# A change to a kernel

A Trainium2 kernel in raw Bass. Each change is traced through the code before it is run; then its result is given, and at the end why.

## The inputs

From the reference program:

~~~python
D_MODEL = 1024
BATCH = 1
SEQ = 512
DEPTH = 2
CHUNK = 64
HEAD_DIM = 64
ATT_HEADS = 6
ATT_WIDTH = ATT_HEADS * HEAD_DIM
ATT_LEFT_CHUNKS = 8
ATT_BAND = (ATT_LEFT_CHUNKS + 1) * CHUNK
REL_CLIP = 128
CONV_WIDTH = D_MODEL // 4
CONV_KERNEL = 31
RET_HEADS = 6
RET_WIDTH = RET_HEADS * HEAD_DIM
D_MIX = ATT_WIDTH + CONV_WIDTH + RET_WIDTH
D_IN = 3 * ATT_WIDTH + 2 * CONV_WIDTH + 4 * RET_WIDTH
SPLITS = (ATT_WIDTH, 2 * ATT_WIDTH, 3 * ATT_WIDTH,
          3 * ATT_WIDTH + 2 * CONV_WIDTH,
          3 * ATT_WIDTH + 2 * CONV_WIDTH + RET_WIDTH,
          3 * ATT_WIDTH + 2 * CONV_WIDTH + 2 * RET_WIDTH,
          3 * ATT_WIDTH + 2 * CONV_WIDTH + 3 * RET_WIDTH)
D_FF = 4 * D_MODEL
ROPE_BASE = 10000.0
EPS = 1e-6
NEG_INF = -1e30
DEPTH_2 = 1
ATTN_PATTERNS = ((128, 1), (512, 4), (2048, 16))
N_PATTERNS = 3
HEADS_PER_PATTERN = 4
N_ATTN_HEADS = N_PATTERNS * HEADS_PER_PATTERN
ATTN_WIDTH = N_ATTN_HEADS * HEAD_DIM
Q_BLOCK = 128
REL_BUCKETS = 32
def setup_inputs(seed=0):
    out = dict(first_inputs(seed))
    for name, value in second_inputs(seed + 1).items():
        if name != "x":
            out[name + "_2"] = value
    return out
def setup_inputs(seed=0):
    import zlib
    import numpy as np
    out = dict(_drawn_inputs(seed))
    spreads = {}
    factors = {'norm_mlp_pre': 3.026,
     'norm_mlp_post': 3.213,
     'conv_ln_g': 3.414,
     'conv_ln_b': 3.704,
     'ffn1_norm_2': 8.0,
     'mix_norm_2': 8.0,
     'ssm_a_re_2': 64.0,
     'ssm_a_im_2': 58.008,
     'ssm_log_dt_2': 64.0,
     'ssm_b_re_2': 64.0,
     'ssm_b_im_2': 64.0,
     'ssm_c_re_2': 64.0,
     'ssm_c_im_2': 64.0,
     'rel_table_2': 2.776,
     'mem_norm_2': 8.0,
     'ffn2_norm_2': 24.754,
     'final_norm_2': 8.006}
    for name, (base, spread) in spreads.items():
        noise = np.random.default_rng([zlib.crc32(name.encode()), seed]).standard_normal(out[name].shape)
        drawn = base * np.exp(spread * noise) if base else spread * noise
        out[name] = __import__('jax').numpy.asarray(drawn.astype(out[name].dtype))
    for name, factor in factors.items():
        out[name] = (out[name] * factor).astype(out[name].dtype)
    return out
~~~

## The kernel

This version passes the check below. Parts that the changes do not touch are left out, as marked.

~~~python
from contextlib import ExitStack
import concourse.bass as bass
import numpy as np
from concourse import mybir
F32 = mybir.dt.float32
F32R = mybir.dt.float32r
I32 = mybir.dt.int32
ALU = mybir.AluOpType
ACT = mybir.ActivationFunctionType
AX_X = mybir.AxisListType.X
P = 128
SEQ = 512
TOKT = SEQ // P
DM = 1024
KD = DM // P
DEPTH = 2
HD = 64
# ... lines 18 to 36 left out
SSM_W = 512
SSM_G = 16
SSM_N = 64
STILES = SSM_W // SSM_G * SSM_N // P
# ... lines 41 to 50 left out
WCOLS = 256
# ... lines 52 to 54 left out
class Piece:
    def __init__(self, rows, cols, w, kt, kind, src="", group=None, narrow=False):
        self.rows, self.cols, self.w, self.kt, self.kind, self.src = rows, cols, w, kt, kind, src
        self.group, self.narrow = group, narrow
def number(*parts):
# ... lines 60 to 68 left out
        b.tiles = b.w // P if b.kind == "feat" else (MEMT if b.src == "w_kv" else TOKT)
# ... lines 70 to 80 left out
    for b in pieces:
        b.t0 = sum(groups[:b.g])
        b.bank = 0 if b.narrow else 2 * (b.g % 2)
        if b.first:
            banks = [b.bank + (m if b.kind == "feat" else m // 2) for m in range(b.tiles)]
            b.need = [last_tile[q] for q in banks]
            for m, q in enumerate(banks):
                last_tile[q] = b.t0 + m + 1
# ... lines 89 to 100 left out
ONCE = Turn()
def layer_pieces():
    out = []
    a = ATT_W
    def feat(c0, c1):
        for c in range(c0, c1, WCOLS):
            out.append(Piece(0, c, min(WCOLS, c1 - c), KD, "feat", "w_in"))
    def tok(c0, c1):
        for c in range(c0, c1, WCOLS):
            out.append(Piece(0, c, min(WCOLS, c1 - c), KD, "tok", "w_in"))
    feat(3 * a, 3 * a + 2 * CONV_W)
    feat(0, 2 * a)
    tok(2 * a, 3 * a)
    r = 3 * a + 2 * CONV_W
    feat(r, r + 2 * RET_W)
    tok(r + 2 * RET_W, r + 3 * RET_W)
    feat(r + 3 * RET_W, r + 4 * RET_W)
    for c in range(0, DM, WCOLS):
        out.append(Piece(0, c, WCOLS, KD, "feat", "w_out"))
    for half in range(2):
        for j in range(8):
            out.append(Piece(0, half * 2048 + j * WCOLS, WCOLS, KD, "feat", "w_up"))
        for j in range(4):
            for kb in range(2):
                out.append(Piece(half * 2048 + kb * KB, j * WCOLS, WCOLS, KD, "feat", "w_down",
# ... lines 126 to 128 left out
def third_pieces():
    out, start = [], {}
    def ffn(name):
        start[name + "_up"] = len(out)
        for j in range(F2 // WCOLS):
            for c in (0, F2):
                out.append(Piece(0, c + j * WCOLS, WCOLS, KD, "feat", name + "_in"))
        start[name + "_down"] = len(out)
        for j in range(DM // WCOLS):
            k0 = 0
            for kt in FFN_PARTS:
                out.append(Piece(k0 * P, j * WCOLS, WCOLS, kt, "feat", name + "_down", group=(name, j)))
# ... lines 141 to 143 left out
    for c in range(0, 512, WCOLS):
        out.append(Piece(0, c, WCOLS, KD, "feat", "w_kv"))
    start["mv"] = len(out)
    for c in range(512, 1024, WCOLS):
        out.append(Piece(0, c, WCOLS, KD, "tok", "w_kv"))
    col = 0
    for name, width, kind in (("u", SSM_W, "feat"), ("q", A2, "feat"), ("k", A2, "feat"), ("v", A2, "tok"),
# ... lines 151 to 157 stand in the diff
        for c in range(0, DM, WCOLS):
            out.append(Piece(0, col + g * DM + c, WCOLS, KD, "feat", "w_in2", narrow=narrow))
    start["glu"] = len(out)
    for c in range(0, DM, WCOLS):
        out.append(Piece(0, DM + c, WCOLS, 4, "feat", "w_glu"))
        out.append(Piece(0, c, WCOLS, 4, "feat", "w_glu"))
    start["attn_up"] = len(out)
    for c in range(0, DM, WCOLS):
        out.append(Piece(0, c, WCOLS, 2, "feat", "w_attn_up"))
    start["xattn_up"] = len(out)
    for c in range(0, DM, WCOLS):
        out.append(Piece(0, c, WCOLS, 4, "feat", "w_xattn_up"))
    start["w_out2"] = len(out)
    for c in range(0, DM, WCOLS):
        out.append(Piece(0, c, WCOLS, KD, "feat", "w_out2"))
    ffn("ffn2")
    return out, start
def build(nc, ins, outs):
    A = ins
    third_part, AT2 = third_pieces()
    plan = number(*(layer_pieces() for _ in range(DEPTH)), third_part)
    n1 = (len(plan) - len(third_part)) // DEPTH
    plan2 = plan[DEPTH * n1:]
    with ExitStack() as ctx:
# ... lines 182 to 190 left out
        h_hi = at("h_hi", [P, KD, SEQ], F32R, 64)
        h_lo = at("h_lo", [P, KD, SEQ], F32R, 80)
# ... lines 193 to 195 left out
        CZ = OZ + 16
        ident = at("ident_sb", [P, P], F32, CZ)
# ... lines 198 to 200 left out
        rs = at("rs", [P, SEQ], F32, CZ + 2)
        pars = [at("par_sb", [P, 128], F32, CZ + 4), at("par_b", [P, 128], F32, CZ + 7)]
        tiny = at("tiny", [P, 64], F32, CZ + 4.5)
        inverse = tiny[:, 32:32 + TOKT]
# ... lines 205 to 208 left out
        av = at("av", [P, TOKT, ATT_W], F32, FZ + 12)
        rv = at("rv", [P, TOKT, RET_W], F32, FZ + 18)
# ... lines 211 to 238 left out
        s_ps = [ctx.enter_context(nc.psum_tensor(f"score{i}", [P, SEQ], F32)) for i in range(2)]
        t_ps = ctx.enter_context(nc.psum_tensor("turned", [P, SEQ], F32))
        o_ps = ctx.enter_context(nc.psum_tensor("mixed", [P, SEQ], F32))
# ... lines 242 to 251 left out
        S = {n: sem(n) for n in names}
# ... lines 253 to 265 left out
        def round_block(act, n, t=ONCE):
# ... lines 267 to 273 left out
            act.activation(w_hi[:, b.slot, 0:size], w_raw[:, b.slot, 0:size], ACT.Copy).then_inc(S["w_rounded"], 1)
# ... lines 275 to 282 left out
        def product(pe, b, hi, lo, t=ONCE, ready=None, k0=None, width=SEQ, tokens=None, between=None, halfway=None, tile_ready=None, each=None):
            tokens = tokens or (lambda m: lambda a: a[:, m * P:(m + 1) * P])
            pe.wait_ge(S["w_rest"], t.n(b.n + 1))
            k0 = b.k0 if k0 is None else k0
            wh, wl = view(w_hi, b), view(w_lo, b)
            for m in range(b.tiles):
                if b.first and b.need[m]:
                    pe.wait_ge(S["g_free"], t.t(b.need[m]))
                for k in range(b.kt):
                    if ready is not None and m == 0:
                        pe.wait_ge(S["h_ready"], ready + k + 1)
                    if tile_ready is not None and m == 0:
                        pe.wait_ge(tile_ready[0], tile_ready[1] + k0 + k + 1)
                    if b.kind == "feat":
                        c = slice(m * P, (m + 1) * P)
                        dst = bank[b.bank + m][:, 0:width]
                        h, r = tile_in(hi, k0 + k), tile_in(lo, k0 + k)
                        trio = ((wh[:, k, c], h), (wh[:, k, c], r), (wl[:, k, c], h))
                    else:
                        pick = tokens(m)
                        dst = bank[b.bank + m // 2][:, (m % 2) * 256:(m % 2) * 256 + b.w]
                        h, r = pick(hi[:, k, :]), pick(lo[:, k, :])
                        trio = ((h, wh[:, k, :]), (h, wl[:, k, :]), (r, wh[:, k, :]))
                    for j, (lhs, rhs) in enumerate(trio):
                        mm = pe.matmul(dst, lhs, rhs, start=b.first and k == 0 and j == 0,
                                       stop=b.last and k == b.kt - 1 and j == 2)
                    if halfway and k == b.kt // 2 - 1:
                        halfway(m)
                    if each and k < b.kt - 1:
                        each(m, k)
                mm.then_inc(S["units"], 1)
                if each:
                    each(m, b.kt - 1)
                if between:
                    between(m)
        def tile_in(a, k):
            return a[k] if isinstance(a, list) else a[:, k, :]
        def partial(pe, b, hi, lo, ks, ready=None):
# ... lines 321 to 323 left out
            for k in ks:
                if ready is not None:
                    pe.wait_ge(S["h_ready"], ready + k + 1)
                for m in range(b.tiles):
# ... lines 328 to 333 left out
                    mm = pe.matmul(dst, wl[:, k, c], hi[:, k, :], start=False, stop=k == b.kt - 1)
                    if k == b.kt - 1:
                        mm.then_inc(S["units"], 1)
# ... lines 337 to 340 left out
        def norm_squares(act, i, src, sq, wait=None, tiles=range(KD)):
            for k in tiles:
                if wait is not None:
                    act.wait_ge(wait[0], wait[1] + k + 1)
                act.activation(sq[:, k, :], src[:, k, :], ACT.Square).then_inc(S["squares"], 1)
        def norm_add(pe, i, sq, k, n=SEQ):
            pe.wait_ge(S["squares"], KD * (i - 1) + k + 1)
            mm = pe.matmul(o_ps[:, 0:n], ones[:], sq[:, k, :], start=k == 0, stop=k == KD - 1)
            if k == KD - 1:
                mm.then_inc(S["norm_sum"], 1)
# ... lines 351 to 365 left out
        def norm_turn(pe, lay):
            pe.wait_ge(S["rs_ready"], 1 + 4 * lay)
            for q in range(TOKT):
                mm = pe.matmul(o_ps[:, q:q + 1], rs[0:1, P * q:P * q + P], ones[0:1, 0:1], start=True, stop=True)
            mm.then_inc(S["norm_turned"], 1)
        def log_and_exp(act):
            act.preload_act_table_set("natural_log_exp_and_others")
        def norm_rooted(act, i, n=SEQ):
            act.wait_ge(S["norm_sum"], i)
            act.activation(rs[:, 0:n], o_ps[:, 0:n], ACT.Ln, scale=1.0 / DM, bias=eps_c[:, 0:1]).then_inc(S["norm_log"], 1)
            act.wait_ge(S["norm_log"], i)
            act.activation(rs[:, 0:n], rs[:, 0:n], ACT.Exp, scale=-0.5).then_inc(S["rs_ready"], 1)
        def norm_turned(dve, lay):
            dve.wait_ge(S["norm_turned"], lay + 1)
            dve.tensor_scalar(inverse, o_ps[:, 0:TOKT], 1.0, None, ALU.mult).then_inc(S["norm_inv"], 1)
        def norm_scale(dve, i, k, src, dst, gain, n=SEQ):
# ... lines 382 to 385 left out
        def split_hi(act, j, src, wait_sem, wait_base, hi=h_hi):
            for k in range(KD):
                act.wait_ge(wait_sem, wait_base + k + 1)
                act.activation(hi[:, k, :], src[:, k, :], ACT.Copy).then_inc(S["norm_hi"], 1)
# ... lines 390 to 397 left out
        def raw_hi(act, k, gain):
            act.activation(h_hi[:, k, :], x_sb[:, k, :], ACT.Copy, scale=gain[:, k:k + 1]).then_inc(S["norm_hi"], 1)
# ... lines 400 to 421 left out
        def opening(pe, pair, i, sq, ready, order=OPENING, turned=None):
            waited = 0
            for at in order:
# ... lines 425 to 429 left out
                else:
# ... lines 431 to 437 left out
                    for m in range(b.tiles):
# ... lines 439 to 444 left out
                        mm = pe.matmul(dst, wl[:, k, c], h_hi[:, k, :], start=False, stop=k == KD - 1)
                        if k == KD - 1:
                            mm.then_inc(S["units"], 1)
# ... lines 448 to 471 left out
            return 2 * b.tiles if b.kind == "feat" else b.tiles
# ... lines 473 to 491 left out
        def begin_sync(sp):
# ... lines 493 to 499 left out
            sp.dma_start(ident[:], A["c_ident"]).then_inc(consts_in, 16)
# ... lines 501 to 506 left out
            for dst, src in ((head_ones, "c_head_ones"), (swap, "c_swap")):
                sp.dma_start(dst[:], A[src]).then_inc(more_consts_in, 16)
# ... lines 509 to 547 left out
        def layer_tensor(pe, lay):
# ... lines 549 to 551 left out
            def layer_norm_mean(j):
                mat, tiles, _ = LN[j]
                for q, m in enumerate(tiles):
                    mm = pe.matmul(t_ps[:], mat[:], out_sb[:, m, :], start=q == 0, stop=q == len(tiles) - 1)
                mm.then_inc(S["ln_mean"], 1)
            def layer_norm_var(j):
                mat, tiles, _ = LN[j]
                pe.wait_ge(S["ln_sq_s"], cnt("ln_sq_s", sum(len(LN[q][1]) for q in range(j + 1))))
                for q, m in enumerate(tiles):
                    mm = pe.matmul(t_ps[:], mat[:], sq_tile(m), start=q == 0, stop=q == len(tiles) - 1)
# ... lines 562 to 574 left out
            def turn(s):
# ... lines 576 to 581 left out
                for j in range(q + 1):
                    mm = pe.transpose(t_ps[:, P * j:P * j + P], probs[:, s % 4, P * j:P * j + P], ident[:])
                mm.then_inc(S["turned_ps"], 1)
            def mix(s):
# ... lines 586 to 590 left out
                for j in range(q + 1):
                    mm = pe.matmul(o_ps[r, P * q:P * q + P], av[:, j, HD * h:HD * h + HD],
# ... lines 593 to 651 left out
            def pair_var(j):
                pe.wait_ge(S["ln_sq_s"], cnt("ln_sq_s", 2 + j))
                for q in range(TOKT):
                    mm = pe.matmul(t_ps[:, 2 * q:2 * q + 2], ret_sq[:, j - 1, P * q:P * q + P],
                                   head_ones[:, 0:P:HD], start=True, stop=True)
                mm.then_inc(S["ln_var"], 1)
            def pair_spread(j):
                pe.wait_ge(S["ret_inv"], cnt("ret_inv", j))
                for q in range(TOKT):
                    for head in range(2):
                        one = pair_inverse[:, 2 * q + head:2 * q + head + 1].broadcast_to([P, HD])
                        mm = pe.matmul(t_ps[HD * head:HD * head + HD, P * q:P * q + P], one, ident[:],
# ... lines 664 to 758 left out
        def layer_scalar(act, lay):
# ... lines 760 to 767 left out
            def evacuate(b, dst):
                for m in range(b.tiles):
                    act.wait_ge(S["units"], b.u0 + (m + 1 if b.kind == "feat" else m // 2 * 2 + 2))
                    if b.kind == "feat":
                        act.activation(dst(m), tile_of(b, m), ACT.Copy).then_inc(S["g_free"], 1)
                    else:
                        act.activation(dst(m), tile_of(b, m), ACT.Copy, scale=inverse[:, m:m + 1]).then_inc(S["g_free"], 1)
# ... lines 775 to 780 left out
            def layer_norm_root(j):
                act.wait_ge(S["ln_var"], cnt("ln_var", j + 1))
                to, src = (pair_inverse, t_ps[:, 0:2 * TOKT]) if j else (conv_rs, t_ps[:])
                act.activation(to, src, ACT.Ln, scale=1.0 / LN[j][2], bias=eps_c[:, 0:1]).then_inc(S["ln_root"], 1)
                act.wait_ge(S["ln_root"], cnt("ln_root", j + 1))
                act.activation(to, to, ACT.Exp, scale=-0.5).then_inc(S["ret_inv" if j else "conv_inv"], 1)
            def evacuate_one(b, m, dst):
                act.wait_ge(S["units"], b.u0 + (m + 1 if b.kind == "feat" else m // 2 * 2 + 2))
                if b.kind == "feat":
                    act.activation(dst, tile_of(b, m), ACT.Copy).then_inc(S["g_free"], 1)
                else:
                    act.activation(dst, tile_of(b, m), ACT.Copy, scale=inverse[:, m:m + 1]).then_inc(S["g_free"], 1)
            def softmax(i):
# ... lines 794 to 799 left out
                if 2 <= i <= N_ATT + 1:
# ... lines 801 to 805 left out
                    act.activation(probs_t[:, p % 2, 0:P * (q + 1)], t_ps[:, 0:P * (q + 1)],
                                   ACT.Copy).then_inc(S["turned"], 1)
                if i >= 3 and (i - 2) % (2 * TOKT) == 0:
                    pair = (i - 2) // (2 * TOKT)
                    act.wait_ge(S["mixed_ps"], cnt("mixed_ps", 2 * TOKT * pair))
                    act.activation(out_sb[:, pair - 1, :], o_ps[:], ACT.Copy).then_inc(S["att_out"], 1)
            round_block(act, plan1[1].n + 2)
            for m in range(2):
                act.wait_ge(S["g_free"], plan1[1].t0 + m + 1)
# ... lines 815 to 853 left out
            def split_mixed(k):
                act.activation(h_hi[:, k, :], out_sb[:, k, :], ACT.Copy).then_inc(S["norm_hi"], 1)
            act.wait_ge(S["act_own"], cnt("act_own", 2))
            act.wait_ge(S["att_out"], cnt("att_out", 3))
            for p in range(PAIRS):
                act.wait_ge(S["ret_mix"], cnt("ret_mix", 2 * TOKT * (p + 1)))
                act.activation(out_sb[:, 5 + p, :], ret_bank[p][:], ACT.Copy).then_inc(S["ret_out"], 1)
# ... lines 861 to 872 left out
            for b in plan1[W_OUT:W_OUT + 4]:
                for m in range(2):
# ... lines 875 to 877 left out
                    act.activation(out_sb[:, k, :], tile_of(b, m), ACT.Copy).then_inc(S["g_free"], 1)
# ... lines 879 to 882 left out
            def squared(b, i, t, half):
                j = b.i - UP[half]
                for m in range(2):
                    act.wait_ge(S["g_free"], t.t(b.t0 + m + 1))
                    act.activation(tt[:, 2 * j + m, :], tt[:, 2 * j + m, :], ACT.Square).then_inc(S["f_sq"], 1)
                for m in range(2):
                    act.wait_ge(S["f_sq"], cnt("f_sq", 16 * half + i * 4 + (2 * j + m + 1)))
                    act.activation(f_hi[:, i * 4 + (2 * j + m), :], tt[:, 2 * j + m, :],
                                   ACT.Copy).then_inc(S["f_hi_s"], 1)
# ... lines 892 to 900 left out
            act.wait_ge(S["g_free"], plan1[DOWN[0]].t0)
            with act.Fori(0, 2) as i:
                t = Turn(i, dn=4, du=8, dt=4)
                for b in plan1[DOWN[0]:DOWN[0] + 4]:
                    if b.last:
                        for m in range(2):
                            act.wait_ge(S["units"], t.u(b.u0 + m + 1))
                            act.activation(out_sb[:, i * 4 + (b.i - DOWN[0]) // 2 * 2 + m, :],
                                           tile_of(b, m), ACT.Copy).then_inc(S["g_free"], 1)
# ... lines 910 to 920 left out
                    norm_squares(act, N0 + 3, out_sb, sq_f, wait=(S["g_free"], last_down), tiles=(k, k + 1))
            norm_squares(act, N0 + 3, out_sb, sq_f, wait=(S["g_free"], last_down), tiles=(KD - 2, KD - 1))
            norm_rooted(act, N0 + 3)
            split_x(act, N0 + 4, sq_f, next_gain, (S["x_done"], cnt("x_done", KD)))
        def layer_vector(dve, lay, step):
# ... lines 926 to 934 left out
            for b, dst in ((plan1[0], ca[:, :, PAD:PAD + SEQ]), (plan1[1], cg)):
                for m in range(2):
                    dve.wait_ge(S["units"], b.u0 + m + 1)
                    dve.tensor_tensor(dst[:, m, :], tile_of(b, m), rs[:], ALU.mult).then_inc(S["g_free"], 1)
# ... lines 939 to 970 left out
            def pair_scale(j):
# ... lines 972 to 974 left out
                dve.tensor_tensor(tile, tile, t_ps[:], ALU.mult).then_inc(S["ret_scaled"], 1)
# ... lines 976 to 1031 left out
            for s, (h, j) in enumerate(rsteps):
                size = SEQ - P * j
                if h == 4 and j == 0:
                    dve.wait_ge(S["ret_mix"], cnt("ret_mix", 2 * TOKT))
# ... lines 1036 to 1069 left out
            def activated(b, i, t, half):
                j = b.i - UP[half]
                dve.wait_ge(S["g_free"], t.t(b.t0))
# ... lines 1073 to 1116 left out
        v2 = at("v2", [P, TOKT, A2], F32, FZ + 48)
# ... lines 1118 to 1123 left out
        bc = at("bc", [P, 4, STILES * SSM_G], F32, FZ + 60)
        bbar = at("bbar", [P, 4, STILES * SSM_G], F32, FZ + 64)
# ... lines 1126 to 1133 left out
        x_kept = nc.dram_tensor("x_kept", [P, KD, SEQ], F32, kind="Internal").ap()
        state = at("state", [P, 2, 2, SEQ], F32, 48)
        z_sin = at("z_sin", [P, 2, 2, SEQ], F32, 56)
        sp_ = at("state_par", [P, 24, STILES], F32, CZ + 5.5)
# ... lines 1138 to 1149 left out
        gates_kept = nc.dram_tensor("gates_kept", [2, P, KD, SEQ], F32, kind="Internal").ap()
# ... lines 1151 to 1153 left out
        keep1 = [rs[:], spare_bc[:]]
        keep2 = [rs[:], spare_x[:, 0, :], spare_x[:, 1, :], spare_end[:]]
        glu_b_t, glu_a_t = [rs[:], spare_end[:]], [spare_x[:, 0, :], spare_x[:, 1, :]]
# ... lines 1157 to 1168 left out
        gate1 = [q2[:, j, :] for j in (1, 3, 5)] + [k2[:, j, :] for j in range(1, 6)]
        gate2_t = at("gate2_t", [P, KD, SEQ], F32, FZ + 60)
        gate2 = [gate2_t[:, j, :] for j in range(KD)]
        mix_sq = at("mix_sq", [P, KD, SEQ], F32, FZ + 60)
        gains2 = {n: par2[:, 8 * i:8 * i + 8] for i, n in enumerate(("ffn1", "mem", "mix", "ffn2", "final"))}
        a_re, a_im, log_dt = (par2[:, 40 + 16 * i:56 + 16 * i] for i in range(3))
# ... lines 1175 to 1181 stand in the diff
                  "g2_hi", "g2_s", "final_s", "stored"]
        S.update({n: sem(n) for n in names2})
        n_up, n_down = F2T, F2T - 2
        first_q = AT2["q"]
# ... lines 1186 to 1199 stand in the diff
        NX = len(xsteps)
        LATER = 2 * PATTERNS * TOKT
        N_ALL = NX + N2
        YS_AT = NX + 8
        spill = [S[f"spill{q}"] for q in range(4)]
# ... lines 1205 to 1207 left out
        for n in range(N_ALL + 3):
            steps_at.setdefault(beats[n * len(beats) // (N_ALL + 3)], []).append(n)
# ... lines 1210 to 1217 left out
        def third_sync(sp):
# ... lines 1219 to 1233 left out
            sp.wait_ge(S["g_free"], plan2[AT2["mk"]].t0)
            sp.dma_start(x_kept, x_sb[:]).then_inc(S["x_kept_s"], 16)
            def keep(b, m):
# ... lines 1237 to 1239 left out
                sp.wait_ge(S["g_free"], b.t0 + m + 1)
# ... lines 1241 to 1243 left out
            for b in plan2[AT2["gate1"]:AT2["gate0"]]:
# ... lines 1245 to 1250 left out
                if b.i == AT2["gate2"]:
                    sp.wait_ge(S["y_s"], 4)
# ... lines 1253 to 1278 left out
        def third_tensor(pe):
            cnt = counts(DEPTH)
            N0 = 1 + 4 * DEPTH
            def ffn(name, g_base, i0, sq, ready):
                up, down = AT2[name + "_up"], AT2[name + "_down"]
                opening(pe, plan2[up:up + 2], i0, sq, ready)
                with pe.Fori(0, 10) as i:
                    for b in plan2[up + 2:up + 4]:
                        product(pe, b, h_hi, h_lo, Turn(i, dn=2, du=4, dt=4))
                for i in range(2):
                    for b in plan2[down:down + 8]:
                        product(pe, b, g_hi, g_lo, Turn(i, dn=8, du=16, dt=4),
# ... lines 1291 to 1293 left out
                            for k in range(KD):
                                norm_add(pe, N0 + 1, mem_t, k, MEM)
            ffn("ffn1", 0, N0, sq_f, cnt("h_ready", 0))
            for b in plan2[AT2["mk"]:AT2["u"]]:
                product(pe, b, m_hi, m_lo, ready=cnt("h_ready", KD) if b.i == AT2["mk"] else None, width=MEM)
                if b.i == AT2["mk"]:
# ... lines 1300 to 1309 stand in the diff
            def scan_in(s):
                pe.wait_ge(S["bt_s"], s + 1)
                if s:
                    pe.wait_ge(S["bu_read"], s)
                for j in range(2):
                    mm = pe.matmul(s_ps[j][:], b_turned[:, s % 2, P * j:P * j + P], u_sb[:, s // 4, :],
                                   start=True, stop=True)
                mm.then_inc(S["bu_ps"], 1)
            def scan_out(s):
                pe.wait_ge(S["real_s"], s + 1)
                pe.wait_ge(S["state_s"], s + 1)
                if s % 4 == 0:
                    pe.wait_ge(S["y_read"], s // 4) if s else pe.wait_ge(S["norm_log"], N0 + 2)
                for j in range(2):
                    mm = pe.matmul(o_ps[:], c_mat[:, s % 4, j, :], state[:, s % 2, j, :],
                                   start=s % 4 == 0 and j == 0, stop=s % 4 == 3 and j == 1)
                mm.then_inc(S["y_ps"], 1)
            turn_b(0)
            pe.wait_ge(S["g_free"], plan2[AT2["q"]].t0)
            for b in plan2[AT2["q"]:AT2["gate2"]]:
                def between(m):
                    s = slot_of(b, m)
                    if s is not None:
                        scan_in(s)
                        if s >= 2:
# ... lines 1335 to 1343 stand in the diff
            def score_free(n):
                if n == 0:
                    pe.wait_ge(S["bu_read"], STILES)
                elif n >= 2 + NX:
                    pe.wait_ge(S["s2_bias"], n - 1 - NX)
                elif n >= 2:
# ... lines 1350 to 1363 left out
            def turn2(n):
# ... lines 1365 to 1371 left out
                else:
                    pe.wait_ge(S["bt_s"], STILES)
                for j in range(size // P):
                    mm = pe.transpose(t_ps[:, P * j:P * j + P], row2[:, n % 3, P * j:P * j + P], ident[:])
                mm.then_inc(S["s2_turn_ps"], 1)
            def mix_x(n):
                h, i = xsteps[n]
                pe.wait_ge(S["s2_turn"], n + 1)
                if i == 0:
                    if h == 0:
                        pe.wait_ge(S["y_read"], 4)
                    elif h == 1:
                        pe.wait_ge(S["g_free"], plan2[AT2["gate2"]].t0)
                    else:
                        pe.wait_ge(S["yx_s"], h - 1)
                for j in range(MEMT):
                    mm = pe.matmul(mix2_bank[h % 2][:, P * i:P * i + P], mv[:, j, P * h:P * h + P],
                                   row2_t[:, n % 2, P * j:P * j + P], start=j == 0, stop=j == MEMT - 1)
                mm.then_inc(S["s2_mix"], 1)
            def mix2(s):
# ... lines 1392 to 1394 left out
                hg = s // TOKT
# ... lines 1396 to 1443 left out
        def third_gpsimd(pool):
            cnt = counts(DEPTH)
            N0 = 1 + 4 * DEPTH
            def silu_by_root(base):
                with pool.Fori(0, 11) as i:
                    for m in range(2):
                        pool.wait_ge(S["silu"], base + i * 2 + (m + 1))
                        pool.tensor_tensor(swi[:, m, :], swi[:, m, :], rs[:], ALU.mult).then_inc(S["silu_r"], 1)
# ... lines 1452 to 1459 left out
            pool.wait_ge(S["bbar_s"], 3)
            def mats(s):
                b = s % 4
                if s >= 4:
                    pool.wait_ge(S["turned_b"], s - 3)
                    pool.wait_ge(S["y_ps"], s - 3)
# ... lines 1466 to 1480 left out
            def sines(s):
                pool.wait_ge(S["scanned"], 2 * s + 2)
                if s >= 2:
                    pool.wait_ge(S["state_s"], s - 1)
# ... lines 1485 to 1504 left out
            pool.wait_ge(S["z_sin_s"], 2 * STILES)
# ... lines 1506 to 1525 left out
        def third_scalar(act):
# ... lines 1527 to 1529 left out
            def evacuate(b, dst, func=ACT.Copy, scale=1.0, width=SEQ, m0=0):
                for m in range(b.tiles):
                    act.wait_ge(S["units"], b.u0 + (m + 1 if b.kind == "feat" else m // 2 * 2 + 2))
                    act.activation(dst(m), tile_of(b, m, width), func, scale=scale).then_inc(S["g_free"], 1)
            def ffn(name, i0):
                up, down = AT2[name + "_up"], AT2[name + "_down"]
                summed = plan2[down].t0
                def gate(b, i, t):
                    for m in range(2):
                        act.wait_ge(S["g_free"], t.t(b.t0 + m + 1))
                        act.activation(swi[:, m, :], swi[:, m, :], ACT.Silu).then_inc(S["silu"], 1)
                def round_gated(b, i, t):
                    for m in range(2):
                        act.wait_ge(S["g_free"], t.t(b.t0 + m + 1))
                        act.activation(g_hi[:, i * 2 + m, :], swi[:, 2 + m, :], ACT.Copy).then_inc(S["g2_hi"], 1)
# ... lines 1545 to 1563 left out
                                norm_squares(act, N0 + 4, x_sb, out_sb, wait=(S["g_free"], summed), tiles=(k, k + 1))
                            if name == "ffn1" and b.i == down + 4 * q + 1 and k >= 0:
                                act.wait_ge(S["h_ready"], cnt("h_ready", 2 * KD))
                                norm_squares(act, N0 + 2, x_sb, x2_sq, wait=(S["g_free"], summed), tiles=(k, k + 1))
# ... lines 1568 to 1577 left out
            norm_squares(act, N0 + 2, x_sb, x2_sq, wait=(S["g_free"], plan2[AT2["ffn1_down"]].t0), tiles=(KD - 2, KD - 1))
            norm_rooted(act, N0 + 2)
            act.wait_ge(S["g_free"], plan2[AT2["mk"]].t0)
            for b in plan2[AT2["mk"]:AT2["u"]]:
                if b.kind == "feat":
# ... lines 1583 to 1589 left out
            act.wait_ge(S["coef_t"], 1)
            act.activation(sp_[:, 2, :], sp_[:, 1, :], ACT.Exp).then_inc(S["coef_a"], 1)
            act.wait_ge(S["coef_t"], 2)
# ... lines 1593 to 1609 left out
            def copy_b(s):
                act.wait_ge(S["turned_b"], s + 1)
                if s >= 2:
                    act.wait_ge(S["bu_ps"], s - 1)
                act.activation(b_turned[:, s % 2, :], t_ps[:, 0:2 * P], ACT.Copy).then_inc(S["bt_s"], 1)
            copy_b(0)
            waves(0)
            due = None
            for b in plan2[AT2["q"]:AT2["gate2"]]:
                for m in range(b.tiles):
# ... lines 1620 to 1625 stand in the diff
                        to, t = (q2, 2 * (b.i - AT2["q"]) + m) if b.i < AT2["k"] else (k2, 2 * (b.i - AT2["k"]) + m)
# ... lines 1627 to 1634 stand in the diff
                        t = 2 * (b.i - AT2["gate1"]) + m
                        dst = keep1[t % 2]
                        if t >= 2:
                            act.wait_ge(spill[t % 2], 16 * (t // 2))
                        else:
                            act.wait_ge(S["bbar_s"], 2)
                    act.activation(dst, src, ACT.Copy).then_inc(S["g_free"], 1)
                    s = slot_of(b, m)
                    if s is not None and s + 1 < STILES:
# ... lines 1644 to 1646 left out
            def copy_turned(n):
# ... lines 1648 to 1651 left out
                act.activation(row2_t[:, n % 2, 0:size], t_ps[:, 0:size], ACT.Copy).then_inc(S["s2_turn"], 1)
            def copy_mixed(hg):
                g = hg % PATTERNS
                act.wait_ge(S["s2_mix"], NX + TOKT * (hg + 1))
# ... lines 1656 to 1658 left out
                for dst, src in ((pv, mix2_bank[hg % 2]), (mb, bank[3])):
                    d, s_ = dst[:, hg // PATTERNS % 2, g, :], src[:]
                    if r > 1:
                        d, s_ = d.rearrange("p (m r) -> p m r", r=r), s_.rearrange("p (r m) -> p m r", r=r)
                    act.activation(d, s_, ACT.Copy).then_inc(S["s2_out"], 1)
# ... lines 1664 to 1668 left out
            def softmax2(n):
# ... lines 1670 to 1676 left out
                elif n < N_ALL:
# ... lines 1678 to 1682 left out
                group, left = divmod(n - 2, TOKT)
                if left == 0 and 1 <= group <= XH:
                    h = group - 1
                    act.wait_ge(S["s2_mix"], TOKT * (h + 1))
                    act.activation(yx[:, h, :], mix2_bank[h % 2][:], ACT.Copy).then_inc(S["yx_s"], 1)
# ... lines 1688 to 1692 left out
                if YS_AT <= n < YS_AT + 4:
                    act.wait_ge(S["s2_mix"], NX)
                    act.activation(ys_hi[:, n - YS_AT, :], u_sb[:, n - YS_AT, :],
                                   ACT.Copy).then_inc(S["ys_hi_s"], 1)
            for b in plan2[AT2["gate2"]:AT2["glu"]]:
                for m in range(2):
# ... lines 1699 to 1703 left out
                    if b.i < AT2["gate0"]:
                        if t == 0:
                            act.wait_ge(spill[0], spill_base[0])
                        if t == 1:
                            act.wait_ge(S["state_s"], STILES)
# ... lines 1709 to 1714 left out
                    act.activation(dst, tile_of(b, m), ACT.Copy).then_inc(S["g_free"], 1)
                round_block(act, b.n + 2)
                if b.i == AT2["gate2"]:
                    for a in range(4):
                        act.wait_ge(S["y_s"], a + 1)
                        act.activation(u_sb[:, a, :], u_sb[:, a, :], ACT.Gelu_apprx_tanh).then_inc(S["gelu_s"], 1)
                    log_and_exp(act)
                    act.wait_ge(S["gelu_s"], 4)
            for q in range(4):
                act.wait_ge(spill[q], spill_base[q] + 32)
            for b in plan2[AT2["glu"]:AT2["attn_up"]]:
# ... lines 1726 to 1732 left out
                    act.activation(dst, tile_of(b, m), func).then_inc(S["g_free"], 1)
                round_block(act, b.n + 2)
                if p == 0 and j == 1:
                    weights_of(SLOTS - 1)
                    act.wait_ge(S["g_free"], plan2[AT2["glu"] + 1].t0)
                    for tile in glu_b_t + total:
                        act.activation(tile, tile, ACT.Sigmoid).then_inc(S["sig"], 1)
                if p == 1 and j == 1:
                    act.wait_ge(S["s2_mix"], N_ALL)
                    act.wait_ge(S["yx_s"], XH)
                    for k in range(4):
                        act.activation(yx_hi[:, k, :], yx[:, k, :], ACT.Copy).then_inc(S["y_hi_s"], 1)
# ... lines 1745 to 1748 left out
                if p == 3 and j == 1:
                    act.wait_ge(S["ya_s"], SLOTS)
                    for k in range(2):
                        act.activation(ya_hi[:, k, :], ya[:, k, :], ACT.Copy).then_inc(S["y_hi_s"], 1)
# ... lines 1753 to 1759 left out
            for b in plan2[AT2["xattn_up"]:AT2["w_out2"]]:
                round_block(act, b.n + 2)
                for m in range(2):
                    t = 2 * (b.i - AT2["xattn_up"]) + m
                    act.wait_ge(S["merged"], t + 1)
                    act.activation(mg_hi[:, t, :], total[t], ACT.Copy).then_inc(S["mg_hi_s"], 1)
# ... lines 1766 to 1770 left out
            norm_squares(act, N0 + 4, x_sb, out_sb, wait=(S["g_free"], plan2[AT2["ffn2_down"]].t0), tiles=(KD - 2, KD - 1))
            norm_rooted(act, N0 + 4)
        def third_vector(dve, step):
# ... lines 1774 to 1776 left out
            def ffn(name, g_base, i0):
                up, down = AT2[name + "_up"], AT2[name + "_down"]
                def by_root(b, i, t):
                    dve.wait_ge(S["g_free"], t.t(b.t0))
                    for m in range(2):
                        dve.wait_ge(S["units"], t.u(b.u0 + m + 1))
                        dve.tensor_tensor(swi[:, m, :], tile_of(b, m), rs[:], ALU.mult).then_inc(S["g_free"], 1)
# ... lines 1784 to 1787 left out
                        dve.tensor_tensor(swi[:, 2 + m, :], tile_of(b, m), swi[:, m, :], ALU.mult).then_inc(S["g_free"], 1)
# ... lines 1789 to 1830 left out
            dve.tensor_tensor(row(1), a_re, row(0), ALU.mult).then_inc(S["coef_t"], 1)
# ... lines 1832 to 1836 left out
            dve.tensor_scalar(row(4), row(3), BELOW_PI, -BELOW_PI, ALU.min, ALU.max).then_inc(S["coef_t"], 1)
# ... lines 1838 to 1859 left out
            wide = lambda i: sp_[:, i, :].unsqueeze(2).broadcast_to([P, STILES, SSM_G])
            b_re, b_im = by_state(bc[:, 0, :]), by_state(bc[:, 1, :])
            for out_i, x1, x2, op in ((0, b_re, b_im, ALU.subtract), (1, b_im, b_re, ALU.add)):
                step(dve.tensor_tensor(by_state(bbar[:, out_i, :]), wide(16), x1, ALU.mult))
                step(dve.tensor_tensor(by_state(bbar[:, 2, :]), wide(18), x2, ALU.mult))
                dve.tensor_tensor(bbar[:, out_i, :], bbar[:, out_i, :], bbar[:, 2, :], op).then_inc(S["bbar_s"], 1)
                dve.wait_ge(S["bbar_s"], out_i + 1)
            dve.tensor_scalar(bbar[:, 3, :], bc[:, 3, :], -1.0, None, ALU.mult).then_inc(S["bbar_s"], 1)
            for b in plan2[AT2["u"]:AT2["q"]]:
                rest_block(dve, b.n + 2)
            def phase_step(s, part):
                if s == STILES:
# ... lines 1872 to 1880 left out
                elif part == 1:
# ... lines 1882 to 1885 left out
                    dve.wait_ge(S["fract_low"], s + 1)
                    dve.tensor_scalar(to, to, 0.5, -0.5, ALU.min, ALU.max).then_inc(S["phased"], 1)
            def state_sum(s):
                for w, op, signal in ((0, ALU.subtract, "real_s"), (1, ALU.add, "state_s")):
                    dve.wait_ge(S["z_sin_s"], 2 * s + w + 1)
                    dve.wait_ge(S["z_cos_s"], 2 * s + w + 1)
# ... lines 1892 to 1899 stand in the diff
                    dve.wait_ge(S["z_sin_s"], 2 * s - 2)
                    dve.wait_ge(S["z_cos_s"], 2 * s - 2)
                if s:
                    dve.wait_ge(S["summed"], 2 * s)
                cos, sin = trig[:, s % 2, 0, :], trig[:, s % 2, 1, :]
                br, bi = s_ps[0][:], s_ps[1][:]
                z = [z_sc[:, s % 2, w, :] for w in range(2)]
                dve.tensor_tensor(z[0], br, cos, ALU.mult).then_inc(S["rotated"], 1)
                dve.tensor_tensor(z[1], bi, cos, ALU.mult).then_inc(S["rotated"], 1)
                dve.tensor_tensor(tmp2[:, 0, :], bi, sin, ALU.mult).then_inc(S["rotated"], 1)
# ... lines 1910 to 1915 stand in the diff
                dve.tensor_tensor(z[0], z[0], tmp2[:, 0, :], ALU.add).then_inc(S["summed"], 1)
                dve.tensor_tensor(z[1], z[1], tmp2[:, 1, :], ALU.subtract).then_inc(S["summed"], 1)
                phase_step(s + 1, 1)
                decay = sp_[:, 2, s:s + 1].broadcast_to([P, SEQ])
                for w in range(2):
                    dve.wait_ge(S["summed"], 2 * s + w + 1)
# ... lines 1922 to 1924 left out
                if rest is not None:
# ... lines 1926 to 1928 left out
                if s >= 2:
                    dve.wait_ge(S["y_ps"], s - 1)
# ... lines 1931 to 1933 left out
            def skip(a):
                dve.wait_ge(S["y_ps"], 4 * a + 4)
                dve.scalar_tensor_tensor(out=u_sb[:, a, :], in0=u_sb[:, a, :], scalar=ssm_d[:, a:a + 1], in1=o_ps[:],
                                         op0=ALU.mult, op1=ALU.add).then_inc(S["y_read"], 1)
                dve.wait_ge(S["y_read"], a + 1)
                dve.sem_inc(S["y_s"], 1)
# ... lines 1940 to 1942 left out
            for b in plan2[AT2["q"]:AT2["gate2"]]:
                for m in range(b.tiles):
                    s, last_tile = slot_of(b, m), m == b.tiles - 1
                    if s is not None:
                        scan(s, rest=b.n + 2 if last_tile else None)
                    elif last_tile:
                        rest_block(dve, b.n + 2)
            state_sum(STILES - 1)
            skip(3)
# ... lines 1952 to 2009 left out
            for b in plan2[AT2["glu"]:AT2["attn_up"]]:
                p, j = divmod(b.i - AT2["glu"], 2)
                rest_block(dve, b.n + 2)
                if j:
                    dve.wait_ge(S["sig"], 2 * p + 4)
                    for part_, other in ((0, glu_b_t), (1, glu_a_t)):
                        dve.wait_ge(S["g_free"], b.t0 + 2 * part_)
# ... lines 2017 to 2033 left out
            def gated(b, m, gate, t):
                dve.wait_ge(S["g_free"], b.t0 + m)
                dve.wait_ge(S["units"], b.u0 + m + 1)
                dve.tensor_tensor(gate[t], gate[t], tile_of(b, m), ALU.mult).then_inc(S["g_free"], 1)
                dve.wait_ge(S["g_free"], b.t0 + m + 1)
# ... lines 2039 to 2065 left out
                    dve.tensor_tensor(x_sb[:, k, :], x_sb[:, k, :], tile_of(b, m), ALU.add).then_inc(S["g_free"], 1)
# ... lines 2067 to 2070 left out
            for k in range(KD):
                dve.scalar_tensor_tensor(out=out_sb[:, k, :], in0=x_sb[:, k, :], scalar=gains2["final"][:, k:k + 1],
                                         in1=rs[:], op0=ALU.mult, op1=ALU.mult).then_inc(S["final_s"], 1)
# ... lines 2074 to 2176 left out
    plan2, _ = third_pieces()
# ... lines 2178 to 2204 left out
~~~

## The check

Each version is built for the chip and then run in the instruction-level simulator with its race detector on. The run must end, and the outputs must be finite and agree with the reference within bounds. A version can fail by a data race, a semaphore race, a deadlock, NaN or inf, wrong values, a read of memory that it has not written, or a refusal by the build. The simulator fills memory that was never written with NaN and refuses most reads of bytes that still belong to an earlier tile. The race detector takes semaphore waits and drains, with what follows from them, as order. Queue order serves between TensorE's matmuls and transposes, except in the row-tile case below; on another engine it does not order a compute instruction's write after an earlier compute instruction's read, whatever the distance. It also counts as data races, when nothing orders them, two engines on one PSUM bank and 32-partition quadrant, reads included; two matmuls from different row tiles of one tiling mode into one bank and quadrant; and two Pool instructions in which different Q7 cores both read or both write the same 16 partitions, the cores being counted from each operand's start partition. A wait on an engine's compute instruction covers its earlier compute instructions. Most reads of SBUF or PSUM bytes last written under another tensor's name are refused, padding included.

## Change 1, to the kernel above

~~~diff
--- before.py
+++ after.py
@@ -151,7 +151,7 @@
                               ("xq", 512, "feat")):
         start[name] = len(out)
         for c in range(col, col + width, WCOLS):
-            out.append(Piece(0, c, WCOLS, KD, kind, "w_in2"))
+            out.append(Piece(0, c, WCOLS, KD, "feat" if name == "v" and c > col else kind, "w_in2"))
         col += width
     for g, narrow in ((1, False), (2, True), (0, True)):
         start[f"gate{g}"] = len(out)
@@ -1175,7 +1175,7 @@
         ssm_d = par2[:, 88:92]
         names2 = ["mem_in", "bc_in", "time_in", "mat_zero", "mats", "turns_a", "turns_s", "fract", "fract_low", "phased",
                   "trig_s", "rotated", "summed", "scanned", "z_sin_s", "z_cos_s", "real_s", "x_kept_s", "x_back", "coef_a",
-                  "coef_t", "bbar_s", "turned_b", "bt_s", "bu_ps", "bu_read", "state_s", "y_ps", "y_read", "y_s", "gelu_s",
+                  "coef_t", "bbar_s", "turned_b", "bt_s", "values_turned", "values_kept", "bu_ps", "bu_read", "state_s", "y_ps", "y_read", "y_s", "gelu_s",
                   "t5_in", "s2_ps", "s2_bias", "s2_max", "s2_exp", "s2_prob", "s2_turn_ps", "s2_turn", "s2_mix", "s2_out",
                   "low_s", "weigh", "lowest", "pool_own", "pv_sum", "ya_s", "yx_s", "ys_hi_s", "y_hi_s", "rest2", "merged", "mg_hi_s", "mg_s",
                   "spill0", "spill1", "spill2", "spill3", "gates_in", "sig", "glu_mul",
@@ -1186,14 +1186,14 @@
         n_proj = AT2["gate2"] - first_q
         slot_at = {}
         for s in range(STILES):
-            slot_at[divmod(s * 2 * n_proj // STILES, 2)] = s
+            slot_at[divmod((s * 2 * n_proj + STILES // 2) // STILES, 2)] = s
         def slot_of(b, m):
             half, left = divmod(m + 1, b.tiles // 2)
             return slot_at.get((b.i - first_q, half - 1)) if left == 0 else None
-        def residues(g, i):
-            if g == 0:
-                return lambda a: a[:, i * P:(i + 1) * P]
-            return lambda a: a.rearrange("p (m r) -> p r m", r=4)[:, i, :]
+        flat_values = rs
+        def values_before(b, m):
+            n = 2 * (b.i - AT2["v"] - 1) + m - 1
+            return n if 0 <= n < 4 else None
         steps2 = [(h, g, i) for h in range(SLOTS) for g in range(PATTERNS) for i in range(TOKT)]
         N2 = len(steps2)
         xsteps = [(h, i) for h in range(XH) for i in range(TOKT)]
@@ -1300,10 +1300,24 @@
                     added_total(pe, N0 + 2, x2_sq)
             for b in plan2[AT2["u"]:AT2["q"]]:
                 product(pe, b, h_hi, h_lo, ready=cnt("h_ready", 2 * KD) if b.i == AT2["u"] else None)
+            turned_b, values = [0], [0]
+            def turn_values(n):
+                b = plan2[AT2["v"] + 1 + n // 2]
+                pe.wait_ge(S["g_free"], b.t0 + n % 2 + 1)
+                pe.wait_ge(S["bt_s"], turned_b[0])
+                if n:
+                    pe.wait_ge(S["values_kept"], n)
+                for i in range(TOKT):
+                    mm = pe.transpose(t_ps[:, P * i:P * i + P], flat_values[:, P * i:P * i + P], ident[:])
+                mm.then_inc(S["values_turned"], 1)
+                values[0] = n + 1
             def turn_b(s):
                 pe.wait_ge(S["mats"], 8 * (s + 1))
                 if s:
                     pe.wait_ge(S["bt_s"], s)
+                if values[0]:
+                    pe.wait_ge(S["values_kept"], values[0])
+                turned_b[0] = s + 1
                 for j in range(2):
                     mm = pe.transpose(t_ps[:, P * j:P * j + P], b_mat[:, s % 4, j, :], ident[:])
                 mm.then_inc(S["turned_b"], 1)
@@ -1335,9 +1349,11 @@
                             scan_out(s - 2)
                         if s + 1 < STILES:
                             turn_b(s + 1)
-                g = b.i - AT2["v"]
-                product(pe, b, h_hi, h_lo, tokens=(lambda m: residues(g, m)) if b.kind == "tok" else None,
-                        between=between)
+                def halfway(m):
+                    n = values_before(b, m)
+                    if n is not None:
+                        turn_values(n)
+                product(pe, b, h_hi, h_lo, between=between, halfway=halfway)
             def scan_tail(m, k):
                 if k == KD - 1:
                     scan_out(STILES - 2 + m)
@@ -1620,6 +1636,12 @@
                     if due is not None and (m + 1) % (b.tiles // 2) == 0:
                         waves(due)
                         due = None
+                    n = values_before(b, m)
+                    if n is not None:
+                        c = 256 + P * n
+                        act.wait_ge(S["values_turned"], n + 1)
+                        act.activation(v2[:, :, c:c + P], t_ps[:].rearrange("p (i f) -> p i f", i=TOKT),
+                                       ACT.Copy).then_inc(S["values_kept"], 1)
                     act.wait_ge(S["units"], b.u0 + (m + 1 if b.kind == "feat" else m // 2 * 2 + 2))
                     src = tile_of(b, m)
                     if b.i < AT2["v"]:
@@ -1627,8 +1649,11 @@
                         r = (1, 4, 4)[t // 2]
                         dst = to[:, t, :].rearrange("p (r m) -> p m r", r=r) if r > 1 else to[:, t, :]
                         src = src.rearrange("p (m r) -> p m r", r=r) if r > 1 else src
+                    elif b.i == AT2["v"]:
+                        dst = v2[:, m, 0:256]
                     elif b.i < AT2["xq"]:
-                        dst = v2[:, m, 256 * (b.i - AT2["v"]):256 * (b.i - AT2["v"]) + 256]
+                        dst = flat_values[:].rearrange("p (r m) -> p m r", r=4)
+                        src = src.rearrange("p (m r) -> p m r", r=4)
                     elif b.i < AT2["gate1"]:
                         dst = xq[:, 2 * (b.i - AT2["xq"]) + m, :]
                     else:
@@ -1892,8 +1917,6 @@
                     dve.tensor_tensor(state[:, s % 2, w, :], state[:, s % 2, w, :], z_sin[:, s % 2, w, :],
                                       op).then_inc(S[signal], 1)
             def scan(s, rest=None):
-                if s >= 6 and s % 4 == 2:
-                    skip(s // 4 - 1)
                 dve.wait_ge(S["trig_s"], 3 * s + 3)
                 dve.wait_ge(S["bu_ps"], s + 1)
                 if s >= 2:
@@ -1910,6 +1933,8 @@
                 dve.tensor_tensor(tmp2[:, 1, :], br, sin, ALU.mult).then_inc(S["bu_read"], 1)
                 if s:
                     state_sum(s - 1)
+                if s >= 5 and s % 4 == 1:
+                    skip(s // 4 - 1)
                 phase_step(s + 1, 0)
                 dve.wait_ge(S["rotated"], 3 * s + 3)
                 dve.wait_ge(S["bu_read"], s + 1)
~~~

### Trace

1. The hunks, in order.
 - `third_pieces`: the second and third 256-column pieces of "v" become "feat"; the first stays "tok".
 - `names2`: adds semaphores `values_turned` and `values_kept`.
 - Slot table: rounding added to `slot_at`; `residues` goes; `flat_values = rs` and `values_before(b, m)` arrive.
 - PE: `turn_values(n)` writes `t_ps` from `flat_values`; `turn_b` gains a wait on `values_kept`; `product` is called with `halfway` and without `tokens`.
 - ACT, before evacuating: copies `t_ps` to `v2[:, :, c:c+P]` when `values_before` names an n.
 - ACT, destinations: piece v+0 goes to `v2[:, m, 0:256]`, pieces v+1 and v+2 to `rs`, permuted.
 - DVE: `skip` leaves the head of `scan` (s = 6, 10, 14) and moves behind `state_sum(s - 1)` (s = 5, 9, 13).

2. Shapes first. `number` gives `b.tiles = b.w // P` for "feat", else TOKT for any source but `w_kv`. So v+0 has 4 tiles (m = 0..3); v+1 and v+2 have 2 each. A2 is read as 768 from the three 256-wide q tiles pairs (`r = (1, 4, 4)[t // 2]`) and from 12 heads of 64. The pieces from q are then q 3, k 3, v 3, xq 2, gate1 4, and `n_proj` = 15.

3. The slot table. STILES = 512 // 16 * 64 // 128 = 16. (30s + 8) // 16 gives 0, 2, 4, 6, 8, 9, 11, 13, 15, 17, 19, 21, 23, 24, 26, 28. All are distinct and below 30, so each s gets one place. Half 13 is v+0, m = 3 (s = 7); half 15 is v+1, m = 1 (s = 8); half 17 is v+2, m = 1 (s = 9). For a feat piece `b.tiles // 2` is 1, so m = 0 and 1 map to halves 0 and 1. The table is consistent on the three engines, which all call `slot_of`.

4. The moved `skip`. At s = 5, DVE runs `state_sum(4)` and then `skip(0)`, which waits `y_ps` ≥ 4. Does PE reach `scan_out(3)` without needing anything from later in scan 5? At slot 5 PE issues `scan_in(5)`, then `scan_out(3)`, whose waits are `real_s` ≥ 4 and `state_s` ≥ 4; both come from `state_sum(3)`, run inside scan 4. `scan_out(4)` at slot 6 waits `y_read` ≥ 1, and `skip(0)` gives it in scan 5. For s = 9 and 13 the same arithmetic holds with `scan_out(7)` and `scan_out(11)`. The `u_sb[:, 0, :]` write follows `y_ps` 4, and the PE reads of that tile by `scan_in(0..3)` are earlier PE instructions. No cycle there.

5. `values_before`, by hand: n = 2 * (b.i - AT2["v"] - 1) + m - 1, accepted when 0 <= n < 4.
 - v+1: m = 0 gives -1 (None), m = 1 gives 0.
 - v+2: m = 0 gives 1, m = 1 gives 2.
 - xq+0: m = 0 gives 3, m = 1 gives 4 (None).
 - k pieces: b.i at most v-1, two tiles, so n is at most 2 * (-2) + 1 - 1 = -4, None.
 - v+0: m = 0, 1, 2 give -3, -2, -1; m = 3 gives -2 + 3 - 1 = 0.
 The last is unexpected: the tok piece has a fourth tile, and it passes the test with n = 0. `b.i` is the index within the third part, as `t = 2 * (b.i - AT2["q"]) + m` and `elif b.i == AT2["v"]` require, so v+0 really has b.i - AT2["v"] = 0.

6. What follows on PE for v+0, m = 3? `product` runs `if halfway and k == b.kt // 2 - 1: halfway(m)`, with kt = KD = 8, so after k = 3. `halfway(3)` calls `turn_values(0)`. Its `b = plan2[AT2["v"] + 1 + n // 2]` is v+1, and it issues `pe.wait_ge(S["g_free"], b.t0 + n % 2 + 1)`, that is v+1's t0 + 1. Let T be v+0's t0. Since `b.t0 = sum(groups[:b.g])` and v+0 contributes four tiles, the wait is for `g_free` ≥ T + 5. That means tile 0 of v+1 has been evacuated.

7. Who can raise `g_free` that far? In this phase ACT evacuates, one increment per tile. For v+0 it waits `S["units"], b.u0 + m // 2 * 2 + 2`: tiles 0 and 1 need u0 + 2, tiles 2 and 3 need u0 + 4. PE's `mm.then_inc(S["units"], 1)` for m = 3 stands after the k loop, and k = 4..7 have not been issued. `units` therefore stands at u0 + 3, ACT has raised `g_free` to T + 2, and ACT blocks at m = 2 on u0 + 4.
 PE holds `g_free` ≥ T + 5; ACT holds `units` ≥ u0 + 4. v+1's matmuls come later on PE's own queue, after the blocked wait. No other engine is printed as adding `g_free` between these pieces: DVE's `scan` and `rest_block` here add to other semaphores as far as shown. The cycle closes on every schedule.

8. Would some other order of ACT rescue it? ACT's own hook for v+0, m = 3 also yields n = 0 and would wait `values_turned` ≥ 1, but it stands later still. Even if PE were let through, it would turn `rs` before v+1 wrote it. Neither path frees the wait.

9. The remaining places. Were the stray call absent, `turn_values(0)` at v+1, m = 1, would wait for v+1's tile 0, whose unit was given after m = 0, so that use can be met. `t_ps` is passed between `turn_b` and `turn_values` through `bt_s` ≥ `turned_b[0]` and `values_kept` ≥ `values[0]`. The transposes take F32 from SBUF to PSUM with F32 `ident`, and the PSUM page allows a transpose to write its input dtype. ACT reading PSUM into SBUF is allowed too. The ACT write of `rs` for n = 1 stands after its wait on `values_turned`, so PE's earlier reads are ordered.

10. Two added semaphores: the total in `names` is left out, against the 256 on the core, of which some are reserved. Nothing printed shows the limit reached, so no build refusal is supported. Earlier phases of the run keep their printed lines, apart from the slot spacing of step 3 and `skip` of step 4.

11. Weighing: the fault of steps 5 to 7 is certain and independent of timing: PE waits in the middle of v+0's fourth tile for v+1's first evacuation. No race or wrong value printed is met earlier. The forecast is a hang, with PE on `g_free` and ACT on `units`.

Verdict before the run: it deadlocks (chance of passing: 3 in 100).

### Result

The version deadlocked.

~~~text
DeadlockException: Deadlock detected!
simulate(): machine quiescent with 16 timeline(s) still parked — deadlock:
  core 0 I-11106: parked on SemWait { wait: SyncWait { sync_type: semaphore, id: 195, ant_name: Some("y_ps"), wait_mode: sem_ge_imm, wait_value: Some(6), wait_reg: None }, receive_overhead_ns: 35 }
  core 0 I-13170: parked on SemWait { wait: SyncWait { sync_type: semaphore, id: 112, ant_name: Some("units"), wait_mode: sem_ge_imm, wait_value: Some(318), wait_reg: None }, receive_overhead_ns: 8 }
[cut]
~~~

## Trying a fix

Steps 5 to 7 found this. `units` 318 is likely ACT's wait for v+0's fourth tile; `y_ps` 6 fits Pool's `mats(9)`, served only by `scan_out(5)` after that tile. The PE wait is not visible, the message being cut. `values_before` must refuse v+0 for both callers.

~~~diff
--- before.py
+++ after.py
@@ -1194,5 +1194,5 @@
         def values_before(b, m):
             n = 2 * (b.i - AT2["v"] - 1) + m - 1
-            return n if 0 <= n < 4 else None
+            return n if b.i > AT2["v"] and 0 <= n < 4 else None
         steps2 = [(h, g, i) for h in range(SLOTS) for g in range(PATTERNS) for i in range(TOKT)]
         N2 = len(steps2)
~~~

The guard removes n = 0 from v+0 on PE and ACT alike, leaving n = 0 to 3 once each at v+1, m = 1, both tiles of v+2 and xq+0, m = 0. Each wait in `turn_values` is then met by an earlier tile, and `turn_b(11)` orders all four copies before later PE reads. The remaining risks are left-out users of `rs`, the new slot spacing, and the moved `skip`; none shows a fault in the printed lines. Chance of passing: 87 in 100.

The patched version passed the check.

The pass confirms that the stray n = 0 was the cause and that nothing behind it fails in the simulator; the patched version was not run on a chip. Which queue each printed wait belonged to stays unproven. The guard cures the fault: it adds no wait, and gives up no overlap and no part of the change. PE and ACT share the function, so the one guard mends both callers.

## Why change 1 failed

A queue cannot pass a wait whose signal needs work that lies behind it on that same queue; the rule comes from the code. Before the change all "v" pieces were "tok" and the only hook in their products was `between`, which placed no wait for a later piece's evacuation. A chip would hang too: the Trainium skill's "Debugging Trainium Hangs" lists unsatisfiable semaphore waits as a cause (not run).

The trace in hindsight. Steps 5 to 7 decided it, and they hold. The slot table, the 15 pieces and the `skip` positions recount as given. Step 7 rested on ACT reaching tile 2 past `waves`, whose body is left out; the printed `units` wait fits that. Step 2's width of 768 agrees with 12 heads of 64. The patched version keeps the moved `skip`, the slot rounding, the added semaphores and the `t_ps` handover, so the doubts closed in steps 3, 4, 9 and 10 held in the simulator.

To carry over. When a hook is chosen by an index formula over pieces with different tile counts, evaluate it for every tile of the neighbouring pieces. Then check that the wait it places on a queue is not met only by work behind it on that queue.
